# A change to a kernel

A Trainium2 kernel in raw Bass. Each change is traced through the code before it is run; then its result is given, and at the end why.

## The inputs

From the reference program:

~~~python
D_MODEL = 1024
BATCH = 1
SEQ = 256
DEPTH = 2
GRID_W = 64
CTX_LEN = 256
ROPE_THETA = 10000.0
NORM_EPS = 1e-6
NEG_INF = -1e30
BLOCK = 128
WINDOW = 128
A_HEADS = 8
A_KV_HEADS = 2
A_HEAD_DIM = 64
B_HEADS = 4
B_QK_DIM = 64
B_V_DIM = 2 * B_QK_DIM
A_Q_W = A_HEADS * A_HEAD_DIM
A_KV_W = A_KV_HEADS * A_HEAD_DIM
B_QK_W = B_HEADS * 2 * B_QK_DIM
B_V_W = B_HEADS * B_V_DIM
AB_Q_W = A_Q_W + B_QK_W
AB_IN_W = AB_Q_W + 2 * A_KV_W + B_QK_W + B_V_W
AB_OUT_W = A_Q_W + B_V_W
C_HEADS = 16
C_Q_LORA = 384
C_KV_LORA = 256
C_NOPE = 64
C_ROPE = 32
C_V = 64
C_IN_W = C_Q_LORA + C_KV_LORA + C_ROPE
C_OUT_W = C_HEADS * C_V
FFN_HIDDEN = ((8 * D_MODEL + 3 * 256 - 1) // (3 * 256)) * 256
N_EVEN = (DEPTH + 1) // 2
N_ODD = DEPTH // 2
F32 = jnp.float32
DEPTH_2 = 1
HGRN_HEADS = 4
HGRN_DK = 128
HGRN_DV = 128
HGRN_WIDTH = HGRN_HEADS * HGRN_DK
HGRN_CHUNK = 64
SGU_GROUPS = 4
SGU_CHUNK = 128
SGU_WIDTH = 512
SGU_GROUP_DIM = SGU_WIDTH // SGU_GROUPS
N_EXPERTS = 16
EXPERT_FF = 2048
def setup_inputs(seed=0):
    out = dict(first_inputs(seed))
    for name, value in second_inputs(seed + 1).items():
        if name != "x":
            out[name + "_2"] = value
    return out
def setup_inputs(seed=0):
    import zlib
    import numpy as np
    out = dict(_drawn_inputs(seed))
    spreads = {}
    factors = {'ab_sink': 8.0,
     'diff_lambda': 2.82,
     'diff_subln_g': 2.972,
     'mla_q_norm_g': 8.0,
     'mla_kv_norm_g': 3.647,
     'ctx_2': 6.524,
     'c_ctx_2': 8.0,
     'ada_b_2': 2.875,
     'norm_mix_w_2': 3.489,
     'norm_ffn_w_2': 3.742,
     'hgrn_lb_logits_2': 8.0,
     'hgrn_norm_w_2': 8.0,
     'sgu_norm_w_2': 6.056,
     'sgu_b_2': 6.521}
    for name, (base, spread) in spreads.items():
        noise = np.random.default_rng([zlib.crc32(name.encode()), seed]).standard_normal(out[name].shape)
        drawn = base * np.exp(spread * noise) if base else spread * noise
        out[name] = jnp.asarray(drawn.astype(out[name].dtype))
    for name, factor in factors.items():
        out[name] = (out[name] * factor).astype(out[name].dtype)
    return out
~~~

## The kernel

This version passes the check below. Parts that the changes do not touch are left out, as marked.

~~~python
import math
from contextlib import ExitStack
import concourse.bass as bass
import numpy as np
from concourse import mybir
ALU = mybir.AluOpType
ACT = mybir.ActivationFunctionType
F32 = mybir.dt.float32
U8 = mybir.dt.uint8
AX_X = mybir.AxisListType.X
P = 128
D = 1024
KD = D // P
TX = 256
T2 = 2 * TX
HALF = (slice(0, TX), slice(TX, T2))
GRID_W = 64
# ... lines 18 to 21 left out
AH, AKV, DH = 8, 2, 64
# ... lines 23 to 28 left out
HH = 4
# ... lines 30 to 36 left out
BANKS = 8
# ... lines 38 to 56 left out
def tables():
# ... lines 58 to 63 left out
    def rope(dim):
# ... lines 65 to 68 left out
        col = (t % GRID_W).astype(np.float32)[:, None] * inv
# ... lines 70 to 108 left out
class Signal:
    def __init__(self, sem):
        self.sem, self.planned = sem, 0
# ... lines 112 to 115 left out
def build(nc, A, tab_f, tab_m, vrows, out):
    es = ExitStack()
    with es:
# ... lines 119 to 124 left out
        H = sb("H", [P, KD, T2])
        AR = sb("AR", [P, 15360])
        FTAB = sb("FTAB", [P, FT_W])
        MASK = sb("MASK", [P, MASK_W], U8)
        VEC = sb("VEC", [P, 3 * P])
        MOD = sb("MOD", [P, 3, 48, 2])
        AMP = sb("AMP", [P, 3, 2, KD, 2])
        GATE = sb("GATE", [P, 2, 2, KD, 2])
        RS = sb("RS", [P, T2])
        SC = sb("SC", [P, KD, 2, 32])
        ST = sb("ST", [P, 2, 10])
        SINK = sb("SINK", [P, AH])
        LAM = sb("LAM", [P, 8])
        LB = sb("LB", [P, 6, 8])
# ... lines 139 to 142 left out
        ps = es.enter_context(nc.psum_tensor("ps", [P, BANKS, 512], F32))
        def ft(name, n=None, p=P):
            o, w = FT[name]
            return FTAB[0:p, o:o + (n or w)]
# ... lines 147 to 150 left out
        def ar(off, *dims):
            n = int(np.prod(dims))
            a = AR[:, off:off + n]
            if len(dims) == 1:
                return a
            names = "abc"[:len(dims)]
            return a.rearrange(f"p ({' '.join(names)}) -> p {' '.join(names)}", **dict(zip(names, dims)))
# ... lines 158 to 166 left out
        dve_step, act_step = sem("dve_step"), sem("act_step")
# ... lines 168 to 207 left out
        roped = Signal(sem("roped"))
# ... lines 209 to 218 left out
        slot_of, after, last_in = [], [], [s - SLOTS for s in range(SLOTS)]
        def job(label, *dmas, spare=None, dve=False):
            by_dve.append(dve)
            if spare is None:
                s = min(range(SLOTS), key=lambda a: last_in[a])
                after.append(int(last_in[s]))
                last_in[s] = len(jobs)
            else:
                s = SLOTS + spare
                after.append(-1)
            slot_of.append(s)
            job_at[label] = len(jobs)
            jobs.append(dmas)
# ... lines 232 to 234 left out
        def rows(w, r0, r1, c0, c1):
            k, n = (r1 - r0) // P, c1 - c0
            return (lambda s: ring[:, s, 0:k * n].rearrange("p (k n) -> p k n", k=k),
                    w[r0:r1, c0:c1].rearrange("(k p) n -> p k n", p=P))
# ... lines 239 to 242 left out
        def ada_jobs(l, which=range(12), dve=False):
            w = A["ada_w_2"][0] if l == 2 else A["ada_w"][l]
            for i in which:
                g, k = i // 4, 2 * (i % 4)
                job(("ada", l, i), rows(w, k * P, (k + 2) * P, g * 2048, (g + 1) * 2048), dve=dve)
# ... lines 248 to 251 left out
        def ffn_jobs(l):
            w13, w2 = A["ffn_w13"][l], A["ffn_w2"][l]
            for i in range(KF // 2):
                def dst(half):
                    return lambda s: ring[:, s, :].rearrange("p (k g n) -> p k g n", k=KD, g=2)[:, :, half, :]
                job(("w13", l, i), *((dst(h), w13[:, h * FFN + i * 256:h * FFN + (i + 1) * 256]
                                      .rearrange("(k p) n -> p k n", p=P)) for h in range(2)))
            for n in range(KD):
                ada_jobs(l + 1, BESIDE_W2[l][n], dve=True)
# ... lines 261 to 272 stand in the diff
        held_slot = slot_of[job_at[("ab_out", 1)]]
        last_in[held_slot] = math.inf
        ffn_jobs(0)
        last_in[held_slot] = job_at["w2", 0, 5]
        mw = A["mla_w_in"][0]
        job("mla_q", rows(mw, 0, D, 0, QL))
        job("mla_kv", rows(mw, 0, D, QL, QL + KVL + ROPE))
        def by_part(w, k, heads, h0, width, parts):
            for at, c0, c1 in parts:
                n = heads * (c1 - c0)
                yield (lambda s, at=at, n=n: ring[:, s, at + k * n:at + (k + 1) * n].rearrange("p (h c) -> p h c", h=heads),
                       w[k * P:(k + 1) * P, :].rearrange("p (h c) -> p h c", c=width)[:, h0:h0 + heads, c0:c1])
        for i in range(2):
            job(("wq_b", i), *(d for k in range(3) for d in
                               by_part(A["mla_wq_b"][0], k, 8, 8 * i, CQK, ((0, 0, NOPE), (1536, NOPE, CQK)))))
        job("wkv_b", *(d for k in range(2) for d in
                       by_part(A["mla_wkv_b"][0], k, CH, 0, NOPE + CV, ((0, 0, NOPE), (2048, NOPE, NOPE + CV)))))
        for i in range(2):
            job(("mla_out", i), rows(A["mla_w_out"][0], 0, D, i * 512, (i + 1) * 512))
        job("in2_ctx", rows(A["w_in_2"][0], 0, D, 512, 1024))
        job("in2_ctx1", rows(A["w_in_2"][0], 0, D, 1024, 1280))
        ffn_jobs(1)
        for i in range(11):
            c = [512, 1024, 0, 1536, 2048, 2560, 3072, 3584, 4096, 4608, 5120][i]
            job(("in2", i), rows(A["w_in_2"][0], 0, D, c, c + 512))
        job("branch_a", rows(A["w_branch_a_2"][0], 0, 512, 0, D))
        job("branch_b", rows(A["w_branch_b_2"][0], 0, 512, 0, D))
        for i in range(2):
            job(("out2", i), rows(A["w_out_2"][0], 0, D, i * 512, (i + 1) * 512))
        for e in range(NE):
            for i in range(8):
                w = A[("expert_w_gate_2", "expert_w_up_2")[i // 4]][0, e]
# ... lines 305 to 324 left out
        place, takes = {}, [0] * BANKS
        owed = [0]
        def take(pe, key, fixed=False):
            b = BANKS - 1 if fixed else sum(n for n in takes[:TURN]) % TURN
            use = takes[b]
            takes[b] += 1
            place[key] = (b, use + 1)
            if use:
                pe.wait_ge(bank_free[b], use)
            return b
        def mm(out_, lhsT, rhs, start, stop, full=None):
            m = nc.tensor.matmul(out_, lhsT=lhsT, rhs=rhs, start=start, stop=stop)
            if full is not None:
                m.then_inc(bank_full[full], 1)
            elif owed[0]:
                m.then_inc(weights_used, 1)
                owed[0] -= 1
            return m
        def weights(pe, label):
            j = job_at[label]
            pe.wait_ge(slot_loaded[slot_of[j]], loaded_at[j])
            return ring[:, slot_of[j], :]
# ... lines 347 to 353 left out
        def used():
            owed[0] += 1
            assert owed[0] == 1
        def full_of(eng, key):
            b, use = place[key]
            eng.wait_ge(bank_full[b], use)
            return b
        def freed(eng, key):
            b, use = place[key]
            eng.wait_ge(bank_free[b], use)
        def pe_dense(pe, key, w, col, H_, T, K=KD, M=P, pre=None, between=None):
            b = take(pe, key)
            for k in range(K):
                if pre is not None:
                    pre.ready(pe, k)
                mm(ps[0:M, b, 0:T], w[:, k, col:col + M], H_[:, k, 0:T], k == 0, k == K - 1,
                   b if k == K - 1 else None)
                if between is not None and between[0] == k:
                    between[1].pe(pe)
        class Chain:
            def __init__(self, eng, own):
                self.eng, self.own, self.n = eng, own, 0
            def step(self, ins):
                self.n += 1
                ins.then_inc(self.own, 1)
                self.eng.wait_ge(self.own, self.n)
            def mark(self, ins, sig, value):
                s = sig.sem if isinstance(sig, Signal) else sig
                ins.then_inc(s, 1)
                self.eng.wait_ge(s, value)
            def free(self, ins, key):
                b, use = place[key]
                ins.then_inc(bank_free[b], 1)
                self.eng.wait_ge(bank_free[b], use)
        V = nc.vector
        S = nc.scalar
# ... lines 390 to 394 left out
        tables_loaded = sem("tables_loaded")
# ... lines 396 to 400 left out
        def dve_vectors(c):
# ... lines 402 to 405 left out
            V.tensor_scalar(LAM[:, 4:5], vec("subln"), 1.0 - LAM_INIT, None, ALU.mult).then_inc(vec_ready, 1)
# ... lines 407 to 414 left out
        def dve_small(c):
# ... lines 416 to 420 left out
            lo = [LB[:, i, :].rearrange("p (d h) -> p d h", d=2) for i in range(6)]
# ... lines 422 to 437 left out
        def pe_ada_job(pe, l, n):
            g, i = n // 4, n % 4
            if i == 0:
                take(pe, ("ada", l, g), fixed=True)
            b = place[("ada", l, g)][0]
            w = weights(pe, ("ada", l, n)).rearrange("p (k n) -> p k n", k=2)
            for kk in range(2):
                k = 2 * i + kk
                for j in range(4):
                    mm(ps[32 * j:32 * j + 32, b, :], SC[:, k, l // 2, :], w[:, kk, j * 512:(j + 1) * 512],
                       k == 0, k == 7, b if k == 7 and j == 3 else None)
            used()
        HELD = ring[:, held_slot, :]
        def ada_at(l, g):
            if l == 1:
                return HELD[:, 2048 + 512 * g:2560 + 512 * g]
            return ar(9728 + 512 * g, 512)
        def pe_ada_turn(pe, l, g):
            b = take(pe, ("adaT", l, g))
            freed(pe, ("ada", l, g))
            for i in range(4):
                m = nc.tensor.transpose(ps[:, b, i * P:(i + 1) * P], ada_at(l, g)[:, i * P:(i + 1) * P], ident)
            m.then_inc(bank_full[b], 1)
        def dve_ada_rows(c, l, g):
            b = full_of(c.eng, ("ada", l, g))
            c.free(V.tensor_copy(ada_at(l, g), ps[:, b, :]), ("ada", l, g))
# ... lines 464 to 487 left out
        def pe_part_sums(pe, l, g):
# ... lines 489 to 491 left out
            pe.wait_ge(rows_used, dve_uses(job_at["ada", l, 4 * g + 3]))
            for j in range(4):
                dst, a = [(d, a) for d, a, e in parts(l, g) if a <= j * 512 < e][0]
                mm(ps[32 * j:32 * j + 32, b, :], ROWPICK[:, 0:32], dst[:, j * 512 - a:j * 512 - a + 512], True, g > 0,
# ... lines 496 to 500 left out
        def dve_ada_turned(c, l, g):
            b = full_of(c.eng, ("adaT", l, g))
            src = ps[:, b, :].rearrange("p (i j s) -> p j i s", i=4, j=4)[:, :, :, 0:2]
            dst = MOD[:, l, 16 * g:16 * g + 16, :].rearrange("p (j i) s -> p j i s", j=4)
            c.free(V.tensor_copy(dst, src), ("adaT", l, g))
        def dve_mods(c, l, lo=0, hi=6):
            n = 8 * (hi - lo)
            bias = vec(f"ada_b{l}", 8 * lo, n).unsqueeze(2).broadcast_to([P, n, 2])
            c.step(V.tensor_tensor(MOD[:, l, 8 * lo:8 * hi, :], MOD[:, l, 8 * lo:8 * hi, :], bias, ALU.add))
            for w in range(2):
                if lo <= 3 * w + 1 < hi:
                    g = vec("norm_g", (l * 4 + 2 * w) * 8, 8) if l < 2 else vec(("norm_mix", "norm_ffn")[w], 0, 8)
                    c.step(V.scalar_tensor_tensor(out=AMP[:, l, w, :, :], in0=MOD[:, l, 24 * w + 8:24 * w + 16, :],
                                                  scalar=1.0, in1=g.unsqueeze(2).broadcast_to([P, 8, 2]),
                                                  op0=ALU.add, op1=ALU.mult))
                if l < 2 and lo <= 3 * w + 2 < hi:
                    g = vec("norm_g", (l * 4 + 2 * w + 1) * 8, 8).unsqueeze(2).broadcast_to([P, 8, 2])
                    c.step(V.tensor_tensor(GATE[:, l, w, :, :], MOD[:, l, 24 * w + 16:24 * w + 24, :], g, ALU.mult))
        def pe_adaln0(pe):
            pe.wait_ge(cond_ready, 1)
            for n in range(4):
                pe_ada_job(pe, 0, n)
            pe_ada_turn(pe, 0, 0)
        def dve_adaln0(c):
# ... lines 525 to 545 stand in the diff
                for t in range(tcs):
                    if k == 0:
                        ready(pe, t)
# ... lines 549 to 554 left out
        def act_squares(c, base, chunks, src, sq, wait):
            for k in range(chunks):
                wait(c.eng, k)
                c.mark(S.activation(sq(k), src(k), ACT.Square), squares_ready, base + k + 1)
        def pe_sums(pe, key, chunks, sq, T, wait):
            b = take(pe, key)
            for k in range(chunks):
                wait(pe, k)
                mm(ps[:, b, 0:T], ones, sq(k), k == 0, k == chunks - 1, b if k == chunks - 1 else None)
        def act_rstd(c, key, base, width, T, dst, sig=rstd_ready):
            b = full_of(c.eng, key)
            c.free(S.activation(dst, ps[:, b, 0:T], ACT.Ln, scale=1.0 / width, bias=ft("eps")), key)
            c.mark(S.activation(dst, dst, ACT.Exp, scale=-0.5), sig, base + 1)
        class Pre:
            def __init__(self, name, l, w, halves):
                self.name, self.l, self.w, self.halves, self.T = name, l, w, halves, TX * halves
                self.sq = squares_ready.plan(KD)
                self.rs = rstd_ready.plan(1)
                self.sc = scaled_ready.plan(KD * halves)
                self.h = h_ready.plan(KD * halves)
            def squares(self, k):
                return H[:, k, 0:self.T]
            def act(self, c, wait):
                act_squares(c, self.sq, KD, lambda k: X[:, k, 0:self.T], self.squares, wait)
                act_rstd(c, ("sum", self.name), self.rs, D, self.T, RS[:, 0:self.T])
# ... lines 580 to 589 left out
            def ready_part(self, pe, k, part):
                pe.wait_ge(h_ready.sem, self.h + part * KD + k + 1)
# ... lines 592 to 602 left out
        class PartPre:
            def __init__(self, name, l, w, part):
                self.name, self.l, self.w, self.part, self.t = (name, part), l, w, part, HALF[part]
                self.sq = part_squares[part].plan(KD)
                self.sum = part_sum[part].plan(1)
                self.rs = part_rstd[part].plan(1)
                self.sc = part_scaled[part].plan(KD)
                self.h = part_h[part].plan(KD)
# ... lines 611 to 636 left out
        class PartPost:
            def __init__(self, name, l, w, part, Y, SQ, split=0):
                self.name, self.l, self.w, self.part, self.t, self.Y, self.SQ = name, l, w, part, HALF[part], Y, SQ
                self.split = split
                self.sq = part_squares[part].plan(KD)
                self.sum = part_sum[part].plan(1)
                self.rs = part_rstd[part].plan(1)
                self.x = part_x[part].plan(KD)
# ... lines 645 to 652 left out
            def act_rs(self, c):
                act_rstd(c, ("sum", (self.name, self.part)), self.rs, D, TX, RS[:, self.t], part_rstd[self.part])
# ... lines 655 to 662 left out
            def dve_add(self, c, k):
                freed(c.eng, self.key(k))
                c.step(V.tensor_tensor(self.Y(k)[:, self.t], self.Y(k)[:, self.t], RS[:, self.t], ALU.mult))
                c.mark(V.tensor_tensor(X[:, k, self.t], X[:, k, self.t], self.Y(k)[:, self.t], ALU.add), part_x[self.part],
                       self.x + k + 1)
        def act_norms(c, post, pre, at):
            post.act_rs(c)
            for k in range(KD):
                c.eng.wait_ge(part_x[post.part].sem, post.x + k + 1)
                pre.act_square(c, k)
                at(k)
            pre.act_rs(c)
            for k in range(KD):
                pre.act_shift(c, k)
                at(KD + k)
        def dve_norms(c, post, pre):
            c.eng.wait_ge(part_rstd[post.part].sem, post.rs + 1)
            for k in range(KD):
                post.dve_add(c, k)
                if k >= 2:
                    pre.dve_fold(c, k - 1)
            pre.dve_fold(c, KD - 1)
# ... lines 685 to 693 stand in the diff
                self.groups, self.turned = groups, turned
                self.pe_beside, self.act_beside, self.dve_beside = pe_beside, act_beside, dve_beside
                self.stat = stat_ready.plan(len(groups))
# ... lines 697 to 702 stand in the diff
            def pe_turn(self, pe, i):
                g = self.groups[i]
                for u in range(len(g.vals)):
                    b = take(pe, ("t", g.key, u))
                    pe.wait_ge(probs_ready.sem, self.prob[i] + u + 1)
                    for j in range(g.nk // P):
                        m = nc.tensor.transpose(ps[:, b, j * P:(j + 1) * P], PR[:, i % 2, u, j * P:(j + 1) * P], ident)
                    m.then_inc(bank_full[b], 1)
            def pe_values(self, pe, i):
# ... lines 712 to 717 stand in the diff
                    for u in range(n):
                        mm(ps[u * g.dv:(u + 1) * g.dv, b, 0:P], g.vals[u][j], self.turned(i, u)[:, j // 2, j % 2 * P:(j % 2 + 1) * P],
                           j == 0, j == kc - 1, b if (j, u) == (kc - 1, n - 1) else None)
# ... lines 721 to 733 left out
            def dve_stats(self, c, i):
                g = self.groups[i]
                st = ST[:, i % 2, :]
                for m in range(2):
                    b = full_of(c.eng, ("s", g.key, m))
                    if g.mask is not None:
                        c.step(V.tensor_tensor(ps[:, b, 0:TX], ps[:, b, 0:TX], g.mask, ALU.add))
                    c.step(V.reduce_max(st[:, m:m + 1], ps[:, b, 0:g.nk], axis=AX_X))
                if g.sink is not None:
                    c.step(V.scalar_tensor_tensor(out=st[:, 0:2], in0=st[:, 0:2], scalar=g.scale, in1=g.sink, op0=ALU.mult,
                                                  op1=ALU.max))
                    c.step(V.tensor_tensor(st[:, 8:10], g.sink, st[:, 0:2], ALU.subtract))
                    ins = V.tensor_scalar(st[:, 2:4], st[:, 0:2], -1.0, None, ALU.mult)
                else:
                    ins = V.tensor_scalar(st[:, 2:4], st[:, 0:2], -g.scale, None, ALU.mult)
                c.mark(ins, stat_ready, self.stat + i + 1)
            def act_exp(self, c, i):
# ... lines 751 to 755 left out
                for m in range(2):
                    b = place[("s", g.key, m)][0]
                    c.free(S.activation(PR[:, i % 2, m, 0:g.nk], ps[:, b, 0:g.nk], ACT.Exp, bias=st[:, 2 + m:3 + m],
                                        scale=g.scale, accum_out=st[:, 6 + m:7 + m]), ("s", g.key, m))
# ... lines 760 to 818 left out
        class Pairs:
            def __init__(self, l, i0, T, H_, HID_, sums, four, C, V_, W):
                self.l, self.T, self.HID, self.sums, self.four, self.C, self.V, self.W = l, T, HID_, sums, four, C, V_, W
                self.at = [(i, j) for i in range(i0, NW) for j in range(2)]
                self.x, self.y = slice(0, T), slice(T, 2 * T)
                self.low, self.high = (H_[:, 4 * a:4 * a + 4, :] for a in range(2))
                n = len(self.at)
                self.four_base = four_ready.plan(1)
                self.block_base = blocks_ready.plan(n)
                self.silu = silu_ready.plan(2 * n)
                self.hid = pair_hid.plan(2 * n)
# ... lines 830 to 1026 left out
        def pe_ffn1(pe):
# ... lines 1028 to 1037 left out
            for n in range(KD):
# ... lines 1039 to 1043 left out
                if n == 5:
                    pe_ada_turn(pe, 2, 1)
                if n == 6:
                    pe_part_sums(pe, 2, 2)
            pe_ada_turn(pe, 2, 2)
# ... lines 1049 to 1058 left out
        def dve_ffn1(c):
# ... lines 1060 to 1069 left out
            dve_ada_rows(c, 2, 1)
            dve_ada_turned(c, 2, 1)
            dve_ada_rows(c, 2, 2)
            dve_ada_turned(c, 2, 2)
            dve_mods(c, 2, 2, 6)
            for k in range(1, KD):
                post1f.dve_fold(c, k)
            dve_norms(c, post1f, pre2a[0])
# ... lines 1078 to 1148 stand in the diff
            rot = ps[0:rows, b, 0:n]
            if len(dst.shape) == 3:
                rot = rot.rearrange("p (a b) -> p a b", a=dst.shape[1])
# ... lines 1152 to 1174 stand in the diff
                k0 = 0 if qc < 2 else TX
# ... lines 1176 to 1182 stand in the diff
                maps = [(QK[64 * a:64 * a + 64, h // 2, qc * P:(qc + 1) * P], QK[64 * a:64 * a + 64, 4 + h // 4, k0:T2])
                        for a in range(2)]
                g = h // 4
# ... lines 1186 to 1195 stand in the diff
            h, r = divmod(i - after, 4)
            return h if r == 0 and 0 <= h < BH else None
        def pe_subln(pe, i):
            h = step_of(i, 7)
            if h is not None:
                pe_sums(pe, ("sub", h), 1, lambda k: sub_sq_at(h), T2,
                        lambda e, k: e.wait_ge(squares_ready.sem, sub_sq + h + 1))
        def act_subln(c, i):
# ... lines 1204 to 1210 stand in the diff
        def dve_subln(c, i):
# ... lines 1212 to 1227 stand in the diff
                w = weights(pe, (label, i)).rearrange("p (k n) -> p k n", k=KD)
                for j in range(4):
                    b = take(pe, (name, 4 * i + j))
# ... lines 1231 to 1233 left out
                used()
        FZC = ar(12288, HH, TX)
        FZ1C = X[:, 0:2, HALF[1]]
        def pe_mla_out(pe):
            for n in range(KD):
                if n % 4 == 0:
                    w = weights(pe, ("mla_out", n // 4)).rearrange("p (k n) -> p k n", k=KD)
# ... lines 1241 to 1246 left out
                if n % 4 == 3:
                    used()
                if n == 4:
                    pre2a[1].pe(pe)
            w = weights(pe, "in2_ctx").rearrange("p (k n) -> p k n", k=KD)
            for h in range(HH):
                pe_dense(pe, ("fzc", h), w, h * P, H[:, :, HALF[1]], TX, pre=pre2a[1] if h == 0 else None)
                if h == 0:
                    post1a.pe(pe)
            used()
            w = weights(pe, "in2_ctx1")[:, 0:KD * TX].rearrange("p (k n) -> p k n", k=KD)
            for h in range(2):
                pe_dense(pe, ("fz", 1, h, 1), w, h * P, H[:, :, HALF[1]], TX, between=None if h else (3, pre1f))
            used()
        def act_mla_out(c):
# ... lines 1262 to 1275 left out
            def raw(n):
                if n in (0, 3, 6, 8):
                    h = (0, 3, 6, 8).index(n)
                    b = full_of(c.eng, ("fzc", h))
                    c.free(S.activation(FZC[:, h, :], ps[:, b, 0:TX], ACT.Copy), ("fzc", h))
                if n == 11:
                    first_raw(0)
            def first_raw(h):
                b = full_of(c.eng, ("fz", 1, h, 1))
                c.free(S.activation(FZ1C[:, h, :], ps[:, b, 0:TX], ACT.Copy), ("fz", 1, h, 1))
# ... lines 1286 to 1297 left out
        def pe_ab_out(pe):
            for part in range(2):
# ... lines 1300 to 1306 stand in the diff
                        if n == 0:
                            post0a[0].pe(pe)
                        if n == 4:
                            pre0f[0].pe(pe)
        def act_ab_out(c):
            for k in range(KD):
                post0a[0].act_chunk(c, k)
            def at(n):
                if n in (1, 3, 5, 7, 8, 12):
                    post0a[1].act_chunk(c, (1, 3, 5, 7, 8, 12).index(n))
# ... lines 1317 to 1335 left out
        def pe_mla_in(pe):
            w = weights(pe, "mla_q")[:, 0:KD * QL].rearrange("p (k n) -> p k n", k=KD)
            for j in range(3):
                pe_dense(pe, ("lq", j), w, j * P, H, TX, pre=pre1a[0] if j == 0 else None)
# ... lines 1340 to 1359 left out
            def rotate(i):
                b = take(pe, ("rotm", i))
                freed(pe, ("qr", i))
                mm(ps[:, b, 0:TX], ft("perm_c"), QR[:, i, :], True, True, b)
# ... lines 1364 to 1468 left out
        BC = [ar(7168, HH, T2), ar(9216, HH, T2)]
# ... lines 1470 to 1588 left out
        def dve_hgrn_state(c):
            for d in range(2):
                for t in range(2):
                    b = full_of(c.eng, ("kwt", d, t))
                    dst = BC[d][:, :, TX + t * P:TX + (t + 1) * P]
# ... lines 1594 to 1687 left out
        def dve_level(c, n):
            s = LEV[n]
            for jc in range(2):
# ... lines 1691 to 1694 left out
                else:
                    m = LEVELS.index(s)
                    mask = MASK[:, m * P:(m + 1) * P].unsqueeze(1).broadcast_to([P, HH, P])
# ... lines 1698 to 1803 left out
        def act_gates(c):
# ... lines 1805 to 1824 left out
            S.activation(SGS[:, 0:8], SGS[:, 0:8], ACT.Exp, scale=-0.5).then_inc(svr_ready, 1)
# ... lines 1826 to 1941 left out
        def act_route(c, pre):
            def shift(k):
                c.eng.wait_ge(scaled_ready.sem, pre.sc + k + 1)
# ... lines 1945 to 2166 left out
        def dve_experts(c):
            for e in range(NE):
# ... lines 2169 to 2175 left out
                elif e == 1:
                    dve_gated_picks(c)
                elif e in COMBINE:
# ... lines 2179 to 2182 left out
                    dve_combine(c, COMBINE.index(e))
# ... lines 2184 to 2195 left out
        def act_final(c):
            for t in range(2):
# ... lines 2198 to 2200 left out
                c.step(S.activation(RST[:, 2 + t:3 + t], RST[:, t:t + 1], ACT.Ln, scale=1.0 / D, bias=ft("eps")))
                c.mark(S.activation(RST[:, 4 + t:5 + t], RST[:, 2 + t:3 + t], ACT.Exp, scale=-0.5), rstd_ready, fin_rs + t + 1)
        def dve_final(c):
            c.eng.wait_ge(fw_loaded, 16)
            for t in range(2):
                c.eng.wait_ge(rstd_ready.sem, fin_rs + t + 1)
                c.mark(V.scalar_tensor_tensor(out=OUT[:, t, :].rearrange("p (a n) -> p a n", a=4), in0=rows_at(t),
                                              scalar=RST[:, 4 + t:5 + t], in1=FWR, op0=ALU.mult, op1=ALU.mult),
# ... lines 2209 to 2216 stand in the diff
        def block_sums(at):
            return [[ar(at + 1536 * q + 512 * a, 4, P) for a in range(3)] for q in range(2)]
        pairs0 = Pairs(0, 2, TX, H, HID, block_sums(12288),
                       [ring[:, held_slot, 1024 * a:1024 * (a + 1)].rearrange("p (k t) -> p k t", k=4) for a in range(4)],
                       [RS[:, q * TX:(q + 1) * TX] for q in range(2)],
# ... lines 2222 to 2224 left out
        lat_rs, krope, qrope = rstd_ready.plan(2), roped.plan(1), roped.plan(4)
        attn1 = Attention(mla_groups, mla_turned)
# ... lines 2227 to 2231 left out
        pairs1 = Pairs(1, 1, P, H[:, :, HALF[0]], HID1, block_sums(8192), [ar(13312 + 512 * a, 4, P) for a in range(4)],
# ... lines 2233 to 2239 left out
        C2B, C2C = FTAB[:, FT["perm_c"][0]:FT["perm_c"][0] + 640], RS[:, 0:384]
# ... lines 2241 to 2244 left out
        XIN = ar(0, 4, D)
# ... lines 2246 to 2249 left out
        def _(pe):
            pe_vectors(pe)
            pe_load(pe, "x0", lambda t, k: XIN[:, t, k * P:(k + 1) * P], 4, lambda e, t: e.wait_ge(x_loaded, 32))
# ... lines 2253 to 2261 stand in the diff
            pe.wait_ge(o_ready.sem, sub_o + 4)
            pe_ab_out(pe)
            pe_ffn0(pe)
            pe_mla_in(pe)
            pe.wait_ge(roped.sem, qrope + 4)
# ... lines 2267 to 2273 left out
            for qc in range(2):
                freed(pe, ("o", ("m", CH - 2, qc)))
# ... lines 2276 to 2284 left out
        def _(sp):
            sp.dma_start(VROW, vrows).then_inc(small_loaded, 16)
            sp.dma_start(FTAB[:, 0:FT_FIRST], tab_f[:, 0:FT_FIRST]).then_inc(small_loaded, 16)
            for i, w in enumerate(("x", "ctx")):
                sp.dma_start(XIN[:, 2 * i:2 * i + 2, :], A[w][0].rearrange("(t p) n -> p t n", p=P)
                             ).then_inc(x_loaded, 16)
            for j, dmas in enumerate(jobs):
                s = slot_of[j]
                if j == 5:
                    sp.dma_start(FTAB[:, FT_FIRST:FT_W], tab_f[:, FT_FIRST:FT_W]).then_inc(tables_loaded, 16)
# ... lines 2295 to 2303 left out
                for n, (dst, src) in enumerate(dmas):
                    done = last_loaded[n] if j == len(jobs) - 1 else slot_loaded[s]
                    sp.dma_start(dst(s), src).then_inc(done, 16)
# ... lines 2307 to 2311 left out
        def _(pool):
            pool.wait_ge(tables_loaded, 16)
            pool.dma_start(LV.rearrange("p a b -> p (a b)"), A["diff_lambda"].rearrange("l a b -> l (a b)")
                           .broadcast_to([P, 256])).then_inc(side_loaded, 16)
            pool.dma_start(SINK[:], A["ab_sink"][0:1, :].broadcast_to([P, AH])).then_inc(side_loaded, 16)
            pool.dma_start(MASK[:], tab_m).then_inc(side_loaded, 16)
            pool.wait_ge(roped.sem, qrope + 4)
# ... lines 2319 to 2324 left out
            pool.dma_start(C2C, c2[P:TX, 640:D]).then_inc(ctx_loaded, 16)
            for g in range(2):
                freed(pool, ("o2", g))
            pool.dma_start(WS, A["sgu_w_2"][0].rearrange("g t s -> t g s")).then_inc(late_loaded, 16)
            pool.dma_start(SGN, A["sgu_norm_w_2"][0:1, :].broadcast_to([P, 512])).then_inc(late_loaded, 16)
            pool.dma_start(RW, A["router_w_2"][0].rearrange("(k p) e -> p k e", p=P)).then_inc(late_loaded, 16)
            pool.dma_start(SGB[0:1, :], A["sgu_b_2"].rearrange("l g t -> l (g t)")).then_inc(late_loaded, 16)
            pool.wait_ge(rstd_ready.sem, pre2f.rs + 1)
            for k in range(KD):
                nc.gpsimd.tensor_tensor(H[:, k, 0:TX], X[:, k, 0:TX], RS[:, 0:TX], ALU.mult).then_inc(scaled_ready.sem, 1)
            freed(pool, ("hu", 0))
            pool.dma_start(FWR, A["final_norm_w_2"].rearrange("(o a n) -> o a n", o=1, a=4).broadcast_to([P, 4, TX])
                           ).then_inc(fw_loaded, 16)
        @block.scalar
        def _(act):
# ... lines 2340 to 2345 left out
            attn0.act(c)
# ... lines 2347 to 2360 left out
        def _(dve):
# ... lines 2362 to 2366 left out
            pre0a.dve(c)
            dve_small(c)
            dve_lam(c)
            dve_ab_in(c)
            attn0.dve(c)
            dve_mods(c, 2, 0, 2)
            c.step(V.memset(ROWPICK, 0.0))
            c.step(V.memset(ROWPICK[:, 0:1], 1.0))
            c.mark(V.memset(ROWPICK[:, 33:34], 1.0), pick_c, 1)
            dve_ab_out(c)
# ... lines 2377 to 2388 left out
_INS = ['x', 'ctx', 'ada_w', 'ffn_w13', 'ffn_w2', 'ab_w_in', 'ab_w_out', 'ab_sink',
# ... lines 2390 to 2412 left out
~~~

## The check

Each version is built for the chip and then run in the instruction-level simulator with its race detector on. The run must end, and the outputs must be finite and agree with the reference within bounds. A version can fail by a data race, a semaphore race, a deadlock, NaN or inf, wrong values, a read of memory that it has not written, or a refusal by the build. The simulator fills memory that was never written with NaN and refuses most reads of bytes that still belong to an earlier tile.

## Change 1, to the kernel above

~~~diff
--- before.py
+++ after.py
@@ -261,12 +261,11 @@
                 job(("w2", l, n), rows(w2, 0, FFN, n * P, (n + 1) * P))
         BESIDE_W2 = [[range(0, 1), range(1, 2), range(2, 3), range(3, 5), range(5, 8), range(8, 10), range(10, 12), range(0)],
                      [range(4, 5), range(5, 7), range(7, 8), range(8, 10), range(10, 11), range(11, 12), range(0), range(0)]]
-        AB_COLS = [(0, 512), (512, 1024), (1024, 1280), (1280, 1792), (1792, 2304)]
+        AB_COLS = {"bq": (512, 1024), "bk": (1280, 1792), "bv": (1792, 2304), "akv": (1024, 1280), "aq": (0, 512)}
         ada_jobs(0, range(4))
-        for i, (a, b) in enumerate(AB_COLS):
-            job(("ab_in", i), rows(A["ab_w_in"][0], 0, D, a, b))
-            if i < 4:
-                ada_jobs(0, range(4 + 2 * i, 6 + 2 * i))
+        for name, (a, b) in AB_COLS.items():
+            job(("ab_in", name), rows(A["ab_w_in"][0], 0, D, a, b))
+        ada_jobs(0, range(4, 12))
         ada_jobs(2, range(4))
         for i in range(2):
             job(("ab_out", i), rows(A["ab_w_out"][0], 0, D, i * 512, (i + 1) * 512))
@@ -525,21 +524,26 @@
             dve_ada_rows(c, 0, 0)
             dve_ada_turned(c, 0, 0)
             dve_mods(c, 0, 0, 2)
-        def turns(i):
-            return range(i, i + 1)
+        BESIDE_ADA = ((0, 1), (0, 2), (2, 0))
+        def ada_step(i):
+            n, r = divmod(i - 18, 4)
+            return BESIDE_ADA[n] + (r,) if 0 <= n < 3 else None
         def pe_ada_beside(pe, i):
-            n, G = i // 2, (i - 9) // 8
-            if i % 8 == 1 and G == 0:
-                pe_ada_turn(pe, 2, G)
-            if i % 2 and n < 4:
-                pe_ada_job(pe, 2, n)
+            if ada_step(i - 4) and ada_step(i - 4)[2] == 0:
+                l, g, _ = ada_step(i - 4)
+                pe_ada_turn(pe, l, g)
+            if ada_step(i):
+                l, g, r = ada_step(i)
+                pe_ada_job(pe, l, 4 * g + r)
+        def act_ada_beside(c, i):
+            if ada_step(i) and ada_step(i)[2] == 3:
+                l, g, _ = ada_step(i)
+                b = full_of(c.eng, ("ada", l, g))
+                c.free(S.activation(ada_at(l, g), ps[:, b, :], ACT.Copy), ("ada", l, g))
         def dve_ada_beside(c, i):
-            G = (i - 8) // 8
-            if i % 8 == 0 and G == 0:
-                dve_ada_rows(c, 2, G)
-            G = (i - 10) // 8
-            if i % 8 == 2 and G == 0:
-                dve_ada_turned(c, 2, G)
+            if ada_step(i - 5) and ada_step(i - 5)[2] == 0:
+                l, g, _ = ada_step(i - 5)
+                dve_ada_turned(c, l, g)
         def pe_load(pe, name, at, tcs, ready):
             for k in range(KD):
                 b = take(pe, (name, k))
@@ -685,9 +689,10 @@
             pre.dve_scale(c)
         PR = ar(12288, 2, 2, 512)
         class Group:
-            def __init__(self, key, maps, nk, scale, vals, dv, out, mask=None, sink=None):
+            def __init__(self, key, maps, nk, scale, vals, dv, out, mask=None, sink=None, ropes=None, vkey=None):
                 self.key, self.maps, self.nk, self.scale, self.vals = key, maps, nk, scale, vals
                 self.dv, self.out, self.mask, self.sink = dv, out, mask, sink
+                self.ropes, self.vkey = ropes, vkey
         class Attention:
             def __init__(self, groups, turned, pe_beside=None, act_beside=None, dve_beside=None, act_out=False):
                 self.act_out = act_out
@@ -697,6 +702,8 @@
                 self.prob = [probs_ready.plan(len(g.vals)) for g in groups]
             def pe_scores(self, pe, i):
                 g = self.groups[i]
+                if g.ropes:
+                    pe.wait_ge(roped.sem, g.ropes)
                 banks = [take(pe, ("s", g.key, m)) for m in range(2)]
                 for b, (q, k) in zip(banks, g.maps):
                     mm(ps[:, b, 0:g.nk], q, k, True, True, b)
@@ -712,6 +719,8 @@
                 g = self.groups[i]
                 b = take(pe, ("o", g.key))
                 n, kc = len(g.vals), g.nk // P
+                if g.vkey:
+                    freed(pe, g.vkey)
                 for u in range(n):
                     freed(pe, ("t", g.key, u))
                 for j in range(kc):
@@ -1078,71 +1087,106 @@
         QK = ar(0, 14, T2)
         VA = ar(7168, 4, P)
         VB = ar(7680, 4, 512)
-        TMP = ar(15104, TX)
-        AB_CHUNKS = ([(0, j, j) for j in range(4)] + [(1, j, 6 + j) for j in range(4)] + [(2, 0, 4)]
-                     + [(3, j, 10 + j) for j in range(4)])
-        ROPED = [c for _, _, c in AB_CHUNKS[:9]] + [5] + [c for _, _, c in AB_CHUNKS[9:]]
+        TMP = RS[:, 0:TX]
+        ROPED = [6, 7, 8, 9, 10, 11, 12, 13, 4, 5, 0, 1, 2, 3]
         rope_base = roped.plan(len(ROPED))
+        def roped_by(*chunks):
+            return rope_base + 1 + max(ROPED.index(cq) for cq in chunks)
+        LATER = [("qk", 4), ("qk", 0), "va", ("qk", 1), ("qk", 2), ("qk", 3)]
+        DEALT = ((0, 3), (3, 6), (6, 8))
         def pe_ab_in(pe, pre):
-            turn = []
-            def first_two(w):
-                banks = [take(pe, ("qk", cq)) for cq in range(2)]
-                for part in range(2):
-                    t = HALF[part]
-                    for k in range(KD):
-                        pre.ready_part(pe, k, part)
-                        for cq, b in enumerate(banks):
-                            mm(ps[:, b, t], w[:, k, cq * P:(cq + 1) * P], H[:, k, t], k == 0, k == KD - 1,
-                               b if part and k == KD - 1 else None)
-                pe.wait_ge(tables_loaded, 16)
-                turn.extend(range(2))
-                rotate(turn.pop(0))
-            def rotate(cq):
-                b = take(pe, ("rot", cq))
-                freed(pe, ("qk", cq))
-                mm(ps[:, b, 0:TX], ft("perm_ab"), QK[:, cq, 0:TX], True, True, b)
-            for jb in range(5):
-                n = AB_COLS[jb][1] - AB_COLS[jb][0]
-                w = weights(pe, ("ab_in", jb))[:, 0:KD * n].rearrange("p (k n) -> p k n", k=KD)
-                if jb == 0:
-                    first_two(w)
-                for jj, col, cq in AB_CHUNKS[2:]:
-                    if jj == jb:
-                        pe_dense(pe, ("qk", cq), w, col * P, H, T2)
-                        turn.append(cq)
-                        if len(turn) > 1:
-                            rotate(turn.pop(0))
-                        if cq == 4:
-                            place[("qk", 5)] = place[("qk", 4)]
-                            turn.append(5)
-                if jb in (2, 4):
-                    for t in range(4):
-                        b = take(pe, ("v", jb, t))
-                        width, c0 = (P, P) if jb == 2 else (512, 0)
-                        for k in range(KD):
-                            mm(ps[:, b, 0:width], H[:, k, t * P:(t + 1) * P], w[:, k, c0:c0 + width], k == 0,
-                               k == KD - 1, b if k == KD - 1 else None)
-                if jb in (2, 3):
-                    while turn:
-                        rotate(turn.pop(0))
+            w = ab_weights(pe, "bq")
+            banks = [take(pe, ("qk", 6 + j)) for j in range(2)]
+            for part in range(2):
+                t = HALF[part]
+                for k in range(KD):
+                    pre.ready_part(pe, k, part)
+                    for j, b in enumerate(banks):
+                        mm(ps[:, b, t], w[:, k, j * P:(j + 1) * P], H[:, k, t], k == 0, k == KD - 1,
+                           b if part and k == KD - 1 else None)
+            pe.wait_ge(tables_loaded, 16)
+            for cq in range(8, 14):
+                if cq == 10:
+                    used()
+                    w = ab_weights(pe, "bk")
+                rotate(pe, cq - 2)
+                pe_dense(pe, ("qk", cq), w, (cq - 6) % 4 * P, H, T2)
+            used()
+            rotate(pe, 12)
+            w = ab_weights(pe, "bv")
+            for t in range(4):
+                b = take(pe, ("vb", t))
+                for k in range(KD):
+                    mm(ps[:, b, :], H[:, k, t * P:(t + 1) * P], w[:, k, :], k == 0, k == KD - 1, b if k == KD - 1 else None)
+                if t == 0:
+                    rotate(pe, 13)
+            used()
+        def ab_weights(pe, name):
+            n = AB_COLS[name][1] - AB_COLS[name][0]
+            return weights(pe, ("ab_in", name))[:, 0:KD * n].rearrange("p (k n) -> p k n", k=KD)
+        def rotate(pe, cq):
+            b = take(pe, ("rot", cq))
+            freed(pe, ("qk", 4 if cq == 5 else cq))
+            mm(ps[:, b, 0:TX], ft("perm_ab"), QK[:, cq, 0:TX], True, True, b)
+        def pe_later(pe, i):
+            n, r = divmod(i, 3)
+            if r == 0 and 1 <= n <= len(LATER) and LATER[n - 1] != "va":
+                cq = LATER[n - 1][1]
+                rotate(pe, cq)
+                if cq == 4:
+                    rotate(pe, 5)
+            if n >= len(LATER):
+                return
+            key = LATER[n]
+            if r == 0:
+                take(pe, key, fixed=True)
+            b = place[key][0]
+            lo, hi = DEALT[r]
+            if key == "va":
+                w = ab_weights(pe, "akv")
+                for u in range(lo, hi):
+                    t = u // 2
+                    for k in range(u % 2 * 4, u % 2 * 4 + 4):
+                        mm(ps[:, b, t * P:(t + 1) * P], H[:, k, t * P:(t + 1) * P], w[:, k, P:2 * P], k == 0, k == KD - 1,
+                           b if (t, k) == (3, KD - 1) else None)
+                if r == 2:
+                    used()
+                return
+            cq = key[1]
+            w, col = (ab_weights(pe, "akv"), 0) if cq == 4 else (ab_weights(pe, "aq"), cq * P)
+            for k in range(lo, hi):
+                mm(ps[:, b, :], w[:, k, col:col + P], H[:, k, :], k == 0, k == KD - 1, b if k == KD - 1 else None)
+            if cq == 3 and r == 2:
                 used()
-                if jb == 2:
-                    pe_ada_turn(pe, 0, 1)
-                if jb < 4:
-                    for n in range(4 + 2 * jb, 6 + 2 * jb):
-                        pe_ada_job(pe, 0, n)
-            pe_ada_turn(pe, 0, 2)
+        def act_later(c, i):
+            n, r = divmod(i, 3)
+            if r != 2 or n >= len(LATER):
+                return
+            key = LATER[n]
+            b = full_of(c.eng, key)
+            if key == "va":
+                c.free(S.activation(VA.rearrange("p t n -> p (t n)"), ps[:, b, :], ACT.Copy), key)
+            elif key[1] == 4:
+                for g in range(2):
+                    for h in range(2):
+                        ins = S.activation(QK[64 * h:64 * h + 64, 4 + g, :], ps[64 * g:64 * g + 64, b, :], ACT.Copy)
+                        (c.free(ins, key) if g + h == 2 else c.step(ins))
+            else:
+                c.free(S.activation(QK[:, key[1], :], ps[:, b, :], ACT.Copy), key)
+        def dve_later(c, i):
+            n, r = divmod(i - 4, 3)
+            if r == 0 and 0 <= n < len(LATER) and LATER[n] != "va":
+                cq = LATER[n][1]
+                rope_ab(c, cq)
+                if cq == 4:
+                    rope_ab(c, 5)
         def act_ab_in(c):
-            for jb in range(5):
-                for jj, col, cq in AB_CHUNKS:
-                    if jj == jb and cq != 4:
-                        b = full_of(c.eng, ("qk", cq))
-                        c.free(S.activation(QK[:, cq, :], ps[:, b, :], ACT.Copy), ("qk", cq))
-                if jb in (2, 4):
-                    for t in range(4):
-                        b = full_of(c.eng, ("v", jb, t))
-                        dst, width = (VA[:, t, :], P) if jb == 2 else (VB[:, t, :], 512)
-                        c.free(S.activation(dst, ps[:, b, 0:width], ACT.Copy), ("v", jb, t))
+            for cq in range(6, 14):
+                b = full_of(c.eng, ("qk", cq))
+                c.free(S.activation(QK[:, cq, :], ps[:, b, :], ACT.Copy), ("qk", cq))
+            for t in range(4):
+                b = full_of(c.eng, ("vb", t))
+                c.free(S.activation(VB[:, t, :], ps[:, b, :], ACT.Copy), ("vb", t))
         def dve_rope(c, i, dst, key, tmp, cos, sin, rows=P):
             b = full_of(c.eng, key)
             n = int(np.prod(dst.shape[1:]))
@@ -1152,23 +1196,12 @@
             c.free(V.tensor_tensor(tmp, rot, sin, ALU.mult), key)
             c.step(V.tensor_tensor(dst, dst, cos, ALU.mult))
             c.mark(V.tensor_tensor(dst, dst, tmp, ALU.add), roped, i + 1)
+        def rope_ab(c, cq):
+            dve_rope(c, rope_base + ROPED.index(cq), QK[:, cq, 0:TX], ("rot", cq), TMP, ft("cos_ab"), ft("sin_ab"))
         def dve_ab_in(c):
             c.eng.wait_ge(tables_loaded, 16)
-            for i, cq in enumerate(ROPED):
-                if cq == 4:
-                    b = full_of(c.eng, ("qk", 4))
-                    for g in range(2):
-                        for h in range(2):
-                            ins = V.tensor_copy(QK[64 * h:64 * h + 64, 4 + g, :], ps[64 * g:64 * g + 64, b, :])
-                            (c.free(ins, ("qk", 4)) if g + h == 2 else c.step(ins))
-                dve_rope(c, rope_base + i, QK[:, cq, 0:TX], ("rot", cq), TMP, ft("cos_ab"), ft("sin_ab"))
-                if i == 6:
-                    dve_ada_rows(c, 0, 1)
-                if i == 9:
-                    dve_ada_turned(c, 0, 1)
-            dve_ada_rows(c, 0, 2)
-            dve_ada_turned(c, 0, 2)
-            dve_mods(c, 0, 2, 6)
+            for cq in range(6, 14):
+                rope_ab(c, cq)
         ab_groups = []
         for h in range(BH):
             for qc in range(4):
@@ -1176,7 +1209,7 @@
                 maps = [(QK[64 * m:64 * m + 64, 6 + h, qc * P:(qc + 1) * P], QK[64 * m:64 * m + 64, 10 + h, k0:T2])
                         for m in range(2)]
                 vals = [VB[:, t, h * P:(h + 1) * P] for t in range(k0 // P, 4)]
-                ab_groups.append(Group(("b", h, qc), maps, T2 - k0, DH ** -0.5, [vals], P, H[:, 4 + h, qc * P:(qc + 1) * P]))
+                ab_groups.append(Group(("b", h, qc), maps, T2 - k0, DH ** -0.5, [vals], P, QK[:, 6 + h, qc * P:(qc + 1) * P]))
         for h in range(0, AH, 2):
             for qc in range(4):
                 k0 = 0 if qc < 2 else TX
@@ -1186,10 +1219,13 @@
                 vals = [VA[:, t, g * 64:(g + 1) * 64] for t in range(k0 // P, 4)]
                 mask = ft("window")[:, qc * TX:(qc + 1) * TX] if qc < 2 else None
                 ab_groups.append(Group(("a", h, qc), maps, T2 - k0, DH ** -0.5, [vals, vals], 64,
-                                       H[:, h // 2, qc * P:(qc + 1) * P], mask, SINK[:, h:h + 2]))
+                                       H[:, h // 2, qc * P:(qc + 1) * P], mask, SINK[:, h:h + 2],
+                                       roped_by(4, 5, h // 2), "va"))
         AB_TURNED = ar(14336, 2, 2, TX), ar(11264, 2, 2, TX)
+        def sub_o_at(h):
+            return QK[:, 6 + h, :]
         def sub_sq_at(h):
-            return QK[:, 6 + h, :]
+            return QK[:, 10 + h, :]
         def sub_rs_at(h):
             return QK[:, 10 + h, :]
         def step_of(i, after):
@@ -1204,7 +1240,7 @@
             h = step_of(i, 6)
             if h is not None:
                 freed(c.eng, ("o", ("b", h, 3)))
-                act_squares(c, sub_sq + h, 1, lambda k: H[:, 4 + h, :], lambda k: sub_sq_at(h), lambda e, k: None)
+                act_squares(c, sub_sq + h, 1, lambda k: sub_o_at(h), lambda k: sub_sq_at(h), lambda e, k: None)
             h = step_of(i, 8)
             if h is not None:
                 act_rstd(c, ("sub", h), sub_rs + h, BV, T2, sub_rs_at(h))
@@ -1212,16 +1248,24 @@
             h = step_of(i, 9)
             if h is not None:
                 c.eng.wait_ge(rstd_ready.sem, sub_rs + h + 1)
-                c.mark(V.scalar_tensor_tensor(out=H[:, 4 + h, :], in0=H[:, 4 + h, :], scalar=LAM[:, 4:5],
+                c.mark(V.scalar_tensor_tensor(out=sub_o_at(h), in0=sub_o_at(h), scalar=LAM[:, 4:5],
                                               in1=sub_rs_at(h), op0=ALU.mult, op1=ALU.mult), o_ready, sub_o + h + 1)
         def pe_ab_beside(pe, i):
             pe_subln(pe, i)
-            for n in turns(i):
-                pe_ada_beside(pe, n)
+            pe_later(pe, i)
+            pe_ada_beside(pe, i)
+        def act_ab_beside(c, i):
+            act_subln(c, i)
+            act_later(c, i)
+            act_ada_beside(c, i)
         def dve_ab_beside(c, i):
             dve_subln(c, i)
-            for n in turns(i):
-                dve_ada_beside(c, n)
+            dve_later(c, i)
+            dve_ada_beside(c, i)
+            if i == 28:
+                dve_mods(c, 0, 2, 6)
+        def attended(k):
+            return H[:, k, :] if k < 4 else sub_o_at(k - 4)
         def pe_out(pe, name, label, Hf, T, wait):
             wait(pe)
             for i in range(2):
@@ -1300,7 +1344,10 @@
                 for n in range(KD):
                     if n % 4 == 0:
                         w = weights(pe, ("ab_out", n // 4)).rearrange("p (k n) -> p k n", k=KD)
-                    pe_dense(pe, ("y0", n, part), w, n % 4 * P, H[:, :, HALF[part]], TX)
+                    b = take(pe, ("y0", n, part))
+                    for k in range(KD):
+                        mm(ps[:, b, 0:TX], w[:, k, n % 4 * P:(n % 4 + 1) * P], attended(k)[:, HALF[part]], k == 0, k == KD - 1,
+                           b if k == KD - 1 else None)
                     if part == 1:
                         if n % 4 == 3:
                             used()
@@ -2209,8 +2256,9 @@
                        fin_ready, t + 1)
         pre0a = Pre("pre0a", 0, 0, 2)
         sub_sq, sub_rs, sub_o = squares_ready.plan(4), rstd_ready.plan(4), o_ready.plan(4)
-        attn0 = Attention(ab_groups, lambda i, u: AB_TURNED[i % 2][:, u, :, :], pe_ab_beside, act_subln, dve_ab_beside, act_out=True)
-        y_at = [ar(0, KD, T2), ar(4096, KD, T2)]
+        attn0 = Attention(ab_groups, lambda i, u: AB_TURNED[i % 2][:, u, :, :], pe_ab_beside, act_ab_beside, dve_ab_beside,
+                          act_out=True)
+        y_at = [ar(5120, KD, T2), ar(9216, KD, T2)]
         post0a = [PartPost("y0", 0, 0, p, lambda k: y_at[0][:, k, :], lambda k: y_at[1][:, k, :]) for p in range(2)]
         pre0f = [PartPre("pre0f", 0, 1, p) for p in range(2)]
         yf = ar(11264, KD, T2)
@@ -2253,9 +2301,9 @@
             pre0a.pe(pe)
             pe_adaln0(pe)
             pe_ab_in(pe, pre0a)
-            pe.wait_ge(roped.sem, rope_base + len(ROPED))
+            pe.wait_ge(roped.sem, roped_by(13))
             for t in range(4):
-                freed(pe, ("v", 4, t))
+                freed(pe, ("vb", t))
             attn0.pe(pe)
             for qc in range(4):
                 freed(pe, ("o", ("a", AH - 2, qc)))
~~~

### Trace

1. The hunks in order.
 - Jobs: `AB_COLS` becomes a dict in the order bq, bk, bv, akv, aq. The eight remaining layer-0 ada jobs follow all five.
 - Ada beside: twelve ada jobs at i=18..29 on bank 7, with rows copied by ACT and turns and MOD copies at fixed lags.
 - `Group` gains `ropes` and `vkey`. `pe_scores` and `pe_values` gain waits.
 - ab_in: only chunks 6..13 and VB are made before attention. akv and aq are dealt over i=0..17 through bank 7. `TMP` moves to `RS[:, 0:TX]`.
 - B outputs go to `QK[:, 6+h]`, squares to `QK[:, 10+h]`. `attended(k)` feeds ab_out.
 - `y_at` moves to AR 5120 and 9216. The waits before `attn0` are renamed.

2. Weight order. The jobs are ada 0–3, bq, bk, bv, akv, aq, ada 4–11, ada2 0–3. PE calls `used()` for bq at cq=10, for bk after cq=13, for bv after t=3, for akv at `va` r=2 (i=8), for aq at i=17, then for one ada per step. This matches the job order. From i=3 `("qk", 0)` needs aq while akv is still held. aq is job 8, and with two or more ring slots its slot's predecessor is at most job 6 (bv), which is already owed for release. `used()` asserts one owed release, and `mm` pays it on the next matmul without `full`. After bv that is k=0 of LATER[0], after akv a matmul of `("qk", 1)`, and after each ada job a values matmul or the next job's. No release doubles.

3. Bank 7 rotation. Uses run ada(0,0), then qk4 (i=0..2), qk0 (3..5), va (6..8), qk1 (9..11), qk2 (12..14), qk3 (15..17), ada(0,1) (18..21), ada(0,2) (22..25), ada(2,0) (26..29). At each take `pe.wait_ge(bank_free[b], use)` is met by ACT's `c.free` in the last step of the previous use, one iteration back. For key 4 the four copies are (0,0), (0,1), (1,0), (1,1). Only (1,1) has g+h equal to 2, so there is one free. Every use has exactly one increment.

4. Accumulation in `va`. Units u=0,1,2 cover t=0 whole and the first half of t=1. The next step has u=3,4,5 and the last u=6,7. A `start` at k=0 clears the whole bank's bits, which per the Trainium skill's PSUM page would harm another open group. Does one stay open? Each t finishes at k=7 before the next begins, and the bits of finished columns no longer matter because data is kept. The `full` increment is on (3, 7). A group spread over three steps shares bank 7 with nothing else. For `qk` the spans 0–3, 3–6, 6–8 cover k=0..7 once.

5. Rope counting. DVE does 6..13 in `dve_ab_in`, then at i=4 chunks 4 and 5, i=7 chunk 0, i=13 chunk 1, i=16 chunk 2, i=19 chunk 3. That is the order of `ROPED`, so `c.mark(..., roped, i + 1)` sees consecutive values. PE rotates at i=3, 6, 12, 15, 18, one step earlier each time, with the chunk's ACT copy awaited by `freed(pe, ("qk", 4 if cq == 5 else cq))`. The entry wait `roped_by(13)` is base+8. A-group 16 waits base+11 (DVE at 7), group 20 base+12 (13), group 24 base+13 (16), group 28 base+14 (19). All are early enough. Context columns are not roped, but PE's `freed` already covers their copy.

6. H is now read late. LATER reads all eight chunks of H through i=17, while A outputs write `H[:, h // 2, ...]`. Can group 16's output arrive before i=17's matmuls finish? Group 16's values come around i=17. ACT writes only after that bank's `full`. The tensor engine page says matmuls complete in program order, so earlier H reads are done. The exact loop in 721–733 is left out. B outputs no longer touch H.

7. B outputs in Q. Group (h, qc) writes `QK[:, 6 + h, qc * P:...]`, the very query block that only its own scores read. The write comes after its values, which follow from those scores. Squares go into `QK[:, 10+h]`, head h's keys, last read by scores of group (h,3). ACT first waits `freed(c.eng, ("o", ("b", h, 3)))`. The rstd then overwrites the squares after `full_of(("sub", h))`, when the sum matmul has read them. DVE scales in place after `rstd_ready`. PE's `o_ready` wait of sub_o+4 precedes `pe_ab_out`, where `attended(k)` maps k=4..7 to QK 6..9.

8. RS as scratch. `pre0a.dve(c)` precedes `dve_ab_in` on DVE, and the `Pre` lines that read RS are mostly left out; its ACT write comes before the scale. The last TMP use is at DVE i=19. `post0a`'s rstd writes RS after a PE sum, which is after `o_ready` sub_o+4 from DVE i=21. So the order is closed.

9. Areas of AR, in floats. QK is 0–7168, VA to 7680, VB to 9728, ada rows 9728–11264, AB_TURNED[1] 11264–12288, PR 12288–14336, AB_TURNED[0] 14336–15360. The old TMP at 15104 would have met AB_TURNED[0] now that ropes run during attention; it has moved. Y is 5120–9216 and SQ 9216–13312, clear of attended QK 6..9 at 3072–5120. ACT writes them after a `y0` bank is full, so after every PE read of VB, PR, turned data and ada rows. SQ's tail overlaps yf at 11264 and pairs0's sums at 12288. Those belong to ffn0, whose DVE part follows `dve_ab_out`, though the writing lines are left out.

10. Ada lags. ada(0,1): ACT row copy i=21, turn i=22, DVE i=23. ada(0,2): 25, 26, 27. ada(2,0): 29, 30, 31, inside 32 groups. `dve_mods(c, 0, 2, 6)` at i=28 follows the copy at 27. `dve_mods(c, 2, 0, 2)` comes after `attn0.dve`. Could ACT read GATE or AMP unordered? It waits `stat_ready` for later groups, which DVE raises after i=28. Closed.

11. Deadlock by the seven rotating banks. ACT at i=2 waits for PE's beside at the same i, a tighter lag than before. PE iteration i needs banks freed about seven takes earlier. At i=17 the o bank was t16's, freed by ACT's copy of the turned probabilities at i=16. At i=16, after sub and rot at 15, the takes s16, s16, t, o leave s17 to reuse the sub bank, freed by ACT 16, and the rot bank, freed by DVE 16. Rot at 18 is reused at 20 and freed by DVE 19. No cycle shows, given beside comes last in each step; that order is in left-out lines.

12. Operands. ACT copying PSUM partitions 64g to SBUF 64h has 32-aligned starts; the Trainium skill states no bar on a partition shift. Its fp32 rows sit in one bank. `VA.rearrange` gives 512 columns against 512 in PSUM.

13. Weighing. No fault was found. The riskiest new access is the late H read at i=15 and 16 against A outputs, closed by the `full` wait on group 16's values bank behind in-order matmuls. Residual doubt sits in the hidden loop order and the reuse of AR in ffn0. The forecast is a pass.

Verdict before the run: it passes the check (chance of passing: 80 in 100).

### Result

The version passed the check. It also gave the right result on a Trainium2 chip.

## Why change 1 passed

A near version failed with a data race:

~~~text
RaceCondition: Single-core race (core 0)
READ(GATE) without proper synchronization with prior op WRITE(GATE) which is DVE instruction #369, but this READ is only synchronized with DVE instructions through #366.
Prior Instruction I-12076 : DVE TensorTensor wait:S[dve_step]>=222 out=[dt.float32@GATE_set:[[64, 128], [1, 16]]] in=[dt.float32@MOD_set+32:[[288, 128], [1, 16]], dt.float32@VEC_set+184:[[384, 128], [1, 8], [0, 2]]] op=AluOpType.mult  update:S[dve_step]++1
[cut]
~~~

From that version to this one:

~~~diff
--- before.py
+++ after.py
@@ -1263,4 +1263,6 @@
             dve_later(c, i)
             dve_ada_beside(c, i)
+            if i == 28:
+                dve_mods(c, 0, 2, 6)
         def attended(k):
             return H[:, k, :] if k < 4 else sub_o_at(k - 4)
@@ -2416,5 +2418,4 @@
             dve_ab_in(c)
             attn0.dve(c)
-            dve_mods(c, 0, 2, 6)
             dve_mods(c, 2, 0, 2)
             c.step(V.memset(ROWPICK, 0.0))
~~~

One place that is easy to break is the move of the layer-0 gate arithmetic into attention. `dve_mods` writes `GATE[:, l, w, :, :]`, which a later stage reads.

The passing version runs it under `if i == 28:` in `dve_ab_beside`. DVE still has to raise `stat_ready` for the remaining groups of the 32, through `c.mark(ins, stat_ready, self.stat + i + 1)`. Each `c.step` makes DVE wait for its own result first, so an engine that waits for those later marks is ordered behind the GATE write.

The near version ran the same call after `attn0.dve(c)`, past the last mark. Its message fits: DVE instruction #369 is a multiply whose output starts at `GATE_set` and whose input is `MOD_set+32`, which is `MOD[:, 0, 16:24, :]`, so it writes `GATE[:, 0, 0]`. The READ is synchronized only through #366.

The message is cut before the reader is named. Likely it is ACT in the `post0a` chunks; those lines, and the wait in `act_exp`, are left out. The rule, that an access by another engine needs a wait reaching the write, comes from the message and from the skill's statement that engines synchronize only through semaphores.

The trace in hindsight. The forecast was right. Step 10 decided it: it asked whether GATE could be read unordered and closed it with `stat_ready` marks after i=28. Step 13 ranked the H read riskiest instead.

Step 3 is false in "met by ACT's `c.free` in the last step of the previous use": for the first listed take, `("qk", 4)`, the previous use is ada(0,0), freed by DVE in `dve_ada_rows(c, 0, 0)`; the other eight are freed by ACT.

Three smaller slips did no harm. Step 1 says the waits before `attn0` are renamed, but the `roped` wait is also lowered, from `rope_base + len(ROPED)` (14 marks) to `roped_by(13)` (8 marks), as step 5 has it. Step 2's "after akv a matmul of `("qk", 1)`" is likely wrong: if a group's values run between the besides of i=8 and i=9, their first matmul has no `full` and pays the release, which is still after the reads of akv. Step 11 miscounts: it leaves out one of group 16's two turns, and with seven rotating banks the sub and rot banks of i=15 go to the two turns of group 17, not to s17.

Steps 6 and 11 rested on left-out loop lines; steps 8 and 9 partly on left-out readers and writers. For step 6 the printed lines give more: at i=17 only k=6 and 7 are read, which A outputs do not write. The pass settles those doubts for this build, and the reported chip run gave the right result.

To carry over. When parameter arithmetic is moved beside a pipelined loop, check that its writer still raises, on the write or a later compute instruction, a semaphore that the consuming engine waits on before its read, directly or through another engine; placed after the loop's last such increment, the write is unordered unless a later increment that the reader waits on covers it.
